# A change to a kernel

A Trainium2 kernel in Tile. Each change is traced through the code before it is run; then its result is given, and at the end why.

## The inputs

From the reference program:

~~~python
D_MODEL = 2048
BATCH = 1
SEQ = 256
DEPTH = 1
D_MIX = D_MODEL
RWKV_HEAD = 64
RWKV_WIDTH = D_MIX // 2
RWKV_HEADS = RWKV_WIDTH // RWKV_HEAD
DECAY_LORA = 64
AAA_LORA = 64
GATE_LORA = 160
GN_EPS = 64e-5
QK_NOPE = 128
QK_ROPE = 64
V_HEAD = 128
MLA_WIDTH = D_MIX - RWKV_WIDTH
MLA_HEADS = MLA_WIDTH // V_HEAD
Q_LORA = 512
KV_LORA = 512
ROPE_THETA = 10000.0
Q_BLOCK = 128
D_FF = 5632
CONV_W = 3
NORM_EPS = 1e-6
NEG_INF = -1e30
IN_SPLITS = (RWKV_WIDTH, RWKV_WIDTH, RWKV_WIDTH, DECAY_LORA, AAA_LORA, GATE_LORA,
             Q_LORA, KV_LORA, QK_ROPE)
D_IN = sum(IN_SPLITS)
RWKV_SHIFT_DIM = 3 * RWKV_WIDTH + DECAY_LORA + AAA_LORA + GATE_LORA
kernel_name = 'hybrid_rwkv7_mla_convglu'
~~~

The reference program's inputs, by name, type and shape:

~~~text
x: float32 [1, 256, 2048]
positions: int32 [1, 256]
attn_norm_g: float32 [1, 2048]
w_in: float32 [1, 2048, 4448]
rwkv_mu: float32 [1, 3360]
rwkv_w0: float32 [1, 1024]
rwkv_w2: float32 [1, 64, 1024]
rwkv_a0: float32 [1, 1024]
rwkv_a2: float32 [1, 64, 1024]
rwkv_g2: float32 [1, 160, 1024]
rwkv_k_k: float32 [1, 1024]
rwkv_k_a: float32 [1, 1024]
rwkv_r_k: float32 [1, 16, 64]
rwkv_gn_w: float32 [1, 1024]
rwkv_gn_b: float32 [1, 1024]
mla_q_norm_g: float32 [1, 512]
mla_w_uq: float32 [1, 512, 1536]
mla_kv_norm_g: float32 [1, 512]
mla_w_ukv: float32 [1, 512, 2048]
w_out: float32 [1, 2048, 2048]
ffn_norm_g: float32 [1, 2048]
ffn_w_gate: float32 [1, 2048, 5632]
ffn_w_up: float32 [1, 2048, 5632]
ffn_conv_w: float32 [1, 3, 5632]
ffn_conv_b: float32 [1, 5632]
ffn_w_down: float32 [1, 5632, 2048]
final_norm_g: float32 [2048]
~~~

## The kernel

This version passes the check below.

~~~python
import math
from contextlib import ExitStack
import numpy as np
import concourse.bass as bass
import concourse.tile as tile
from concourse import mybir
from concourse._compat import with_exitstack
F32 = mybir.dt.float32
F32R = mybir.dt.float32r
BF16 = mybir.dt.bfloat16
I32 = mybir.dt.int32
AF = mybir.ActivationFunctionType
ALU = mybir.AluOpType
AX = mybir.AxisListType
P = 128
T = 256
DM = 2048
KT = DM // P
F = 5632
NFT = F // P
NIN = 35
EPS = 1e-6
GN_EPS = 64e-5
EXPH = math.exp(-0.5)
SC = 192.0 ** -0.5
MAGIC = 12582912.0
VOFF = {}
_o = 0
for _n, _w in (("ag", 16), ("mu", 27), ("w0", 8), ("a0", 8), ("kk", 8), ("ka", 8), ("rk", 8),
               ("qg", 4), ("kvg", 4), ("fg", 16), ("c0", NFT), ("c1", NFT), ("c2", NFT), ("cb", NFT)):
    VOFF[_n] = _o
    _o += _w
NVEC = _o
C_ID, C_MK, C_CAUS, C_BLK, C_INVF, C_SGN, NCST = 0, 128, 256, 384, 386, 387, 388
def _two_pi_parts():
    from fractions import Fraction
    tp = Fraction(314159265358979323846264338327950288419716939937510, 10 ** 50) * 2
    out = []
    for lsb in (9, 21, 33):
        c = Fraction(int(tp * 2 ** lsb), 2 ** lsb)
        out.append(float(c))
        tp -= c
    c3r = Fraction(out[2]) + tp
    return out[0], out[1], out[2], float(c3r), float(tp)
@with_exitstack
def hybrid_layer(ctx: ExitStack, tc: tile.TileContext, a: dict, out: bass.AP):
    nc = tc.nc
    V, S, PE = nc.vector, nc.scalar, nc.tensor
    PSUM = bass.MemoryType.PSUM
    sb = ctx.enter_context(tc.tile_pool(name="sb", bufs=1))
    ps = ctx.enter_context(tc.tile_pool(name="ps", bufs=1, space=PSUM))
    dr = ctx.enter_context(tc.tile_pool(name="dr", bufs=1, space=bass.MemoryType.DRAM))
    uid = [0]
    def nm(s):
        uid[0] += 1
        return f"{s}{uid[0]}"
    NT2, NAT, NS4, NRAW, NHI, NLO, NMM, NCH, NT1 = 3, 2, 21, 3, 3, 3, 3, 3, 5
    def s4(dt=F32, n="s4"):
        return sb.tile([P, 1024], dt, tag="s4", name=nm(n), bufs=NS4)
    def sv(n):
        return sb.tile([P, 1024], F32, tag="sv", name=nm(n), bufs=3)
    def a8(n, dt=F32R):
        return sb.tile([P, 8, T], dt, tag="a8", name=nm(n), bufs=4)
    def hl4(n):
        return a8(n).rearrange("p (k s) t -> p k s t", s=2)
    def t1(n, w=T, dt=F32):
        return sb.tile([P, 260], dt, tag="t1", name=nm(n), bufs=NT1)[:, :w]
    def t2(n, w=T, dt=F32):
        return sb.tile([P, 384], dt, tag="t2", name=nm(n), bufs=NT2)[:, :w]
    def st(n, w):
        return sb.tile([P, 32], F32, tag="st", name=nm(n), bufs=8)[:, :w]
    def mm(n="mm"):
        return ps.tile([P, 512], F32, tag="mm", name=nm(n), bufs=NMM)
    def ch(n="ch"):
        return ps.tile([P, 512], F32, tag="ch", name=nm(n), bufs=NCH)
    def at(n="at"):
        return ps.tile([P, 512], F32, tag="at", name=nm(n), bufs=NAT)
    def con(shape, n, dt=F32):
        return sb.tile(shape, dt, name=n, bufs=1)
    pad = con([P, 8], "pad")
    nc.gpsimd.memset(pad, 0.0)
    xT = a["xT"]
    xs_ = [hl4("x") for _ in range(4)]
    pad2 = con([P, 8], "pad2")
    nc.gpsimd.memset(pad2, 0.0)
    vec = con([P, NVEC], "vec")
    cst = con([P, NCST], "cst")
    def vv(name, i, rows=slice(0, P)):
        return vec[rows, VOFF[name] + i:VOFF[name] + i + 1]
    ident = cst[:, C_ID:C_ID + P]
    gmask = cst[:, C_MK:C_MK + P]
    blk2 = cst[:, C_BLK:C_BLK + 2]
    nc.scalar.dma_start(vec, a["vec"])
    def piece(src, dst=None, eng=None):
        raw = sb.tile([P, 1024], F32, tag="raw", name=nm("raw"), bufs=NRAW)
        last_w[0] = nc.sync.dma_start(raw, src).ins
        if dst is None:
            hi = sb.tile([P, 1024], F32R, tag="hi", name=nm("hi"), bufs=NHI)
            lo = sb.tile([P, 1024], F32R, tag="lo", name=nm("lo"), bufs=NLO)
        else:
            hi, lo = (dst.rearrange("p k t -> p (k t)")[:, q * 1024:(q + 1) * 1024] for q in range(2))
        S.copy(hi, raw)
        sub = (eng or V).tensor_tensor(lo, raw, hi.bitcast(F32), ALU.subtract).ins
        if eng is None:
            last_lo[0] = sub
        return hi, lo
    def xsplit(g):
        raw = s4(n="xraw").rearrange("p (k t) -> p k t", k=4)
        nc.sync.dma_start(raw, xT[:, g * 4:(g + 1) * 4, :])
        for j in range(4):
            k = g * 4 + j
            h = xs_[g][:, j, 0, :]
            S.activation(h, raw[:, j, :], AF.Copy, scale=vv("ag", k))
            last_x[0] = V.scalar_tensor_tensor(xs_[g][:, j, 1, :], raw[:, j, :], vv("ag", k),
                                               h.bitcast(F32), ALU.mult, ALU.subtract).ins
        return raw
    last_w, last_lo, last_x = [None], [None], [None]
    pend = []
    def flush(every=False):
        now = [f for n, f in pend if n == 0 or every]
        pend[:] = [(n - 1, f) for n, f in pend if n > 0 and not every]
        for f in now:
            f()
    def prod_b(acc, pieces, act, kt0, n, first, last):
        hi, lo = pieces
        for j in range(n):
            PE.matmul(acc, hi[:, j * P:(j + 1) * P], act(kt0 + j), start=first and j == 0, stop=False,
                      skip_group_check=True)
        for j in range(n):
            PE.matmul(acc[:, :T], lo[:, j * P:(j + 1) * P], act(kt0 + j)[:, 0, :], start=False,
                      stop=last and j == n - 1, skip_group_check=True)
    def joined(dst, acc, scale, rows=slice(0, P)):
        S.copy(dst, acc[rows, T:])
        V.tensor_tensor(dst, acc[rows, :T], dst, ALU.add)
        V.tensor_tensor(dst, dst, scale[rows], ALU.mult)
    def prod_a(accs, pieces, act_hi, act_lo, kt0, n, first, last, tbs=(0, 1)):
        hi, lo = pieces
        for j in range(n):
            wh, wl = hi[:, j * 512:(j + 1) * 512], lo[:, j * 512:(j + 1) * 512]
            for tb in tbs:
                ah = act_hi(kt0 + j)[:, tb * P:(tb + 1) * P]
                al = act_lo(kt0 + j)[:, tb * P:(tb + 1) * P]
                PE.matmul(accs[tb], ah, wh, start=first and j == 0, stop=False)
                PE.matmul(accs[tb], ah, wl, start=False, stop=False)
                PE.matmul(accs[tb], al, wh, start=False, stop=last and j == n - 1)
    x_hl = lambda k: xs_[k // 4][:, k % 4, :, :]
    def in_tile(i, pf=mm):
        acc = pf()
        for h in range(2):
            eng = nc.gpsimd if h and 17 <= i < 25 else None
            prod_b(acc, piece(a["win"][i, h], eng=eng), x_hl, h * 8, 8, h == 0, h == 1)
        flush()
        return acc
    def rsqrt(src, scale, eps, w, eng=None, part=None):
        e = eng or nc.gpsimd
        m, y, t = st("rm", w), st("ry", w), st("rt", w)
        if part is None:
            e.tensor_scalar(m, src, 0.5 * scale, 0.5 * eps, ALU.mult, ALU.add)
        else:
            e.tensor_scalar(part, part, 0.5 * scale, 0.5 * eps, ALU.mult, ALU.add)
            e.tensor_scalar(m, src, 0.5 * scale, part, ALU.mult, ALU.add)
        e.tensor_scalar(y.bitcast(I32), m.bitcast(I32), -0.5, float(0x5f3759df - 2 ** 22 - 2 ** 31), ALU.mult, ALU.add)
        for _ in range(3):
            if e is V and w == 1:
                V.scalar_tensor_tensor(t, y, m, y, ALU.mult, ALU.mult)
            else:
                e.tensor_tensor(t, y, y, ALU.mult)
                e.tensor_tensor(t, t, m, ALU.mult)
            if e is V:
                V.scalar_tensor_tensor(y, t, -1.5, y, ALU.add, ALU.mult)
            else:
                e.tensor_scalar(t, t, -1.5, None, ALU.add)
                e.tensor_tensor(y, y, t, ALU.mult)
        return y
    def bcast(rs, dst, pf=ch, tf=t1):
        pb = pf("rsb")
        for tb in range(2):
            dg = tf("dg", P)
            V.tensor_scalar(dg, ident, rs[:, tb:tb + 1], None, ALU.mult)
            PE.matmul(pb[:, tb * P:(tb + 1) * P], ones, dg, start=True, stop=True)
        return V.tensor_copy(dst, pb[:, :T]).ins
    def sq_acc(pss, sq, first, last):
        for tb in range(2):
            PE.matmul(pss[tb][:, 0:2], sq[:, tb * P:(tb + 1) * P], ones[:, 0:2], start=first, stop=last)
    def sq_rs(pss, n):
        m = st("ssm", 2)
        for tb in range(2):
            V.tensor_copy(m[:, tb:tb + 1], pss[tb][:, 0:1])
        return rsqrt(m, 1.0 / n, EPS, 2)
    cosR = con([P, T], "cosR")
    sinR = con([P, T], "sinR")
    def rope_tables():
        rp = [t2("rp", 384) for _ in range(3)]
        wide = s4(n="rw")
        posi = s4(n="rposi")[:, 0:T]
        nc.gpsimd.dma_start(posi.bitcast(I32), a["pos"].broadcast_to([P, T]))
        c1, c2, c3, c3r, c4r = _two_pi_parts()
        tpi = 2.0 * math.pi
        ang, k0, kh, lo = (wide[:, i * T:(i + 1) * T] for i in range(4))
        w, sn, cn = (u[:, :T] for u in rp)
        with tc.issue_after(last_x[0]):
            V.tensor_copy(ang, posi.bitcast(I32))
        V.tensor_scalar(ang, ang, cst[:, C_INVF:C_INVF + 1], None, ALU.mult)
        def rnd(dst, src, scale):
            V.tensor_scalar(dst, src, scale, MAGIC, ALU.mult, ALU.add)
            V.tensor_scalar(dst, dst, MAGIC, None, ALU.subtract)
        def fms(k, c, x=ang, o=ang):
            V.scalar_tensor_tensor(o, k, -c, x, ALU.mult, ALU.add)
        e24, e12 = 2.0 ** 24, 2.0 ** 12
        rnd(k0, ang, 1.0 / (tpi * e24))
        fms(k0, c1 * e24)
        fms(k0, c2 * e24)
        rnd(kh, ang, 1.0 / (tpi * e12))
        fms(kh, c1 * e12)
        fms(kh, c2 * e12)
        fms(k0, c3 * e24)
        V.tensor_scalar(lo, kh, c3r * e12, None, ALU.mult)
        V.scalar_tensor_tensor(lo, k0, c4r * e24, lo, ALU.mult, ALU.add)
        V.tensor_tensor(w, ang, lo, ALU.subtract)
        rnd(w, w, 1.0 / tpi)
        fms(w, c1)
        fms(w, c2)
        V.tensor_tensor(ang, ang, lo, ALU.subtract)
        fms(w, c3r)
        V.tensor_scalar(ang, ang, 3.1415925, -3.1415925, ALU.min, ALU.max)
        S.activation(sinR, ang, AF.Sin, scale=cst[:, C_SGN:C_SGN + 1])
        S.activation(cn, ang, AF.Sin, scale=0.5)
        S.activation(cn, cn, AF.Square)
        V.tensor_scalar(cosR, cn, -2.0, 1.0, ALU.mult, ALU.add)
    def sigmoid_(t, rows=slice(0, P)):
        S.activation(t[rows], t[rows], AF.Tanh, scale=0.5)
        V.tensor_scalar(t[rows], t[rows], 0.5, 0.5, ALU.mult, ALU.add)
    ones = con([P, P], "ones")
    nc.gpsimd.memset(ones, 1.0)
    wps = at("wps")
    for _ in range(20):
        PE.matmul(wps[:, :P], ones, ones, start=True, stop=True)
    hb = [con([P, 260], f"hb{i}") for i in range(2)]
    for u in hb:
        nc.gpsimd.memset(u[:, 0:2], 0.0)
    hbn = [0]
    def hbuf():
        hbn[0] += 1
        return hb[hbn[0] % 2][:, 0:258]
    early = s4(n="early")
    cmask = early[:, 3 * T:4 * T]
    nc.gpsimd.memset(cmask, 1.0)
    nc.gpsimd.memset(cmask.rearrange("p (c t) -> p c t", t=64)[:, :, 0:1], 0.0)
    warm = st("warm", 2)
    S.activation(warm, ones[:, 0:2], AF.Sin)
    acc0 = [mm(), mm(), at()]
    pcs = {}
    wt0 = (0, 25, 26)
    ssx = st("ssx", 4)
    kacc = {}
    def sums(h):
        for tb in range(2):
            t, o = s4(n="xt"), h * 2 + tb
            nc.sync.dma_start(t, a["x"][tb * P:(tb + 1) * P, h * 1024:(h + 1) * 1024])
            S.activation(t, t, AF.Square, accum_out=ssx[:, o:o + 1])
    with tc.manual_schedule(engines={mybir.EngineType.SP}):
        for g in range(4):
            xsplit(g)
            if g == 0:
                nc.scalar.dma_start(cst, a["cst"])
            if g % 2 == 0:
                for i in range(2):
                    pcs[i, g // 2] = piece(a["win"][wt0[i], g // 2])
            for i in range(2):
                hl = tuple(u[:, (g % 2) * 512:(g % 2 + 1) * 512] for u in pcs[i, g // 2])
                prod_b(acc0[i], hl, x_hl, g * 4, 4, g == 0, g == 3)
        for h in range(2):
            prod_b(acc0[2], piece(a["win"][26, h]), x_hl, h * 8, 8, h == 0, h == 1)
        sums(0)
        kacc[0] = in_tile(1)
        dve0 = last_lo[0]
        sums(1)
        kacc[1] = in_tile(2, ch)
        rsB = sb.tile([P, T], F32, tag="rsB", name="rsB", bufs=1)
        V.tensor_tensor(ssx[:, 0:2], ssx[:, 0:2], ssx[:, 2:4], ALU.add)
        bcast(rsqrt(ssx[:, 0:2], 1.0 / DM, EPS, 2, V), rsB)
        kacc[2] = in_tile(3, ch)
        rope_tables()
        lora = s4(n="lora")
        nc.sync.dma_start(lora, a["lora"])
    om_mu = con([P, 27], "om_mu")
    nkk = con([P, 8], "nkk")
    hkk = con([P, 8], "hkk")
    hka = con([P, 8], "hka")
    om_ka = con([P, 8], "om_ka")
    hw0 = con([P, 16], "hw0")
    brk = con([P, 8, 2], "brk")
    with tc.issue_after(dve0):
        V.tensor_scalar(om_mu, vec[:, VOFF["mu"]:VOFF["mu"] + 27], -1.0, 1.0, ALU.mult, ALU.add)
        V.tensor_scalar(nkk, vec[:, VOFF["kk"]:VOFF["kk"] + 8], -1.0, None, ALU.mult)
        V.tensor_scalar(hkk, vec[:, VOFF["kk"]:VOFF["kk"] + 8], 0.5, None, ALU.mult)
        V.tensor_scalar(hka, vec[:, VOFF["ka"]:VOFF["ka"] + 8], 0.5, None, ALU.mult)
        V.tensor_scalar(om_ka, vec[:, VOFF["ka"]:VOFF["ka"] + 8], -0.5, 1.0, ALU.mult, ALU.add)
        V.tensor_scalar(hw0, vec[:, VOFF["w0"]:VOFF["w0"] + 16], 0.5, None, ALU.mult)
        V.tensor_tensor(brk, vec[:, VOFF["rk"]:VOFF["rk"] + 8].unsqueeze(2).broadcast_to([P, 8, 2]),
                        blk2.unsqueeze(1).broadcast_to([P, 8, 2]), ALU.mult)
    cmb = con([P, 3 * P], "cmb", BF16)
    nc.gpsimd.memset(cmb[:, P:2 * P], 0.0)
    idb = con([P, P], "idb", BF16)
    with tc.issue_after(dve0):
        for b in (0, 2):
            V.tensor_copy(cmb[:, b * P:(b + 1) * P], cst[:, C_CAUS:C_CAUS + P])
        V.tensor_copy(idb, ident)
    def shifted(acc, i, rows=slice(0, P), dst=None):
        h = hbuf()[:, 1:258]
        joined(h[rows, 1:257], acc, rsB, rows)
        o = t1("sh") if dst is None else dst
        S.activation(o[rows], h[rows, 1:257], AF.Copy, scale=om_mu[rows, i:i + 1])
        V.scalar_tensor_tensor(o[rows], h[rows, 0:256], vv("mu", i, rows), o[rows], ALU.mult, ALU.add)
        return o
    sg1 = con([P, T], "sg1")
    sg2 = con([P, T], "sg2")
    kpe = [con([P, T], f"kpe{h}") for h in range(2)]
    for h in range(2):
        nc.gpsimd.memset(kpe[h], 0.0)
    wa = shifted(acc0[0], 0, dst=early[:, 2 * T:3 * T])
    S.activation(wa[0:64], wa[0:64], AF.Tanh)
    shifted(acc0[1], 25, dst=sg1)
    sigmoid_(sg1)
    AR = [s4(n="AR").rearrange("p (g c s t) -> p g c s t", g=2, c=4, s=2) for _ in range(4)]
    BK = [s4(n="BK").rearrange("p (g c s t) -> p g c s t", g=2, c=4, s=2) for _ in range(4)]
    PC = con([P, 8, 4], "PC")
    def kv_(pp, g):
        return BK[pp][:, g, :, 0, :]
    def bv_(pp, g):
        return BK[pp][:, g, :, 1, :]
    def decay(pp):
        tw, ta, pi = (s4(n=u)[:, 0:2 * T] for u in ("tw", "ta", "pi"))
        pw, pa = ch("lw"), ch("la")
        for g in range(2):
            p = pp * 2 + g
            cs = slice(g * T, (g + 1) * T)
            for rows, dst in ((slice(0, 64), pw), (slice(64, 128), pa)):
                PE.matmul(dst[:, cs], lora[rows, p * P:(p + 1) * P], wa[rows], start=g == 0, stop=True,
                          skip_group_check=True)
        for g in range(2):
            p = pp * 2 + g
            cs = slice(g * T, (g + 1) * T)
            S.activation(tw[:, cs], pw[:, cs], AF.Tanh, bias=hw0[:, p:p + 1], scale=0.5)
            S.activation(ta[:, cs], pa[:, cs], AF.Tanh, bias=hw0[:, 8 + p:9 + p], scale=0.5)
        S.activation(tw, tw, AF.Copy, bias=0.5, scale=0.5)
        for g in range(2):
            cs = slice(g * T, (g + 1) * T)
            V.tensor_tensor_scan(tw[:, cs], cmask, tw[:, cs], 0.0, ALU.mult, ALU.add)
        S.activation(pi, tw, AF.Exp, scale=EXPH)
        S.activation(AR[pp][:, :, :, 1, :], tw.rearrange("p (g c t) -> p g c t", g=2, t=64), AF.Exp, scale=-EXPH)
        for g in range(2):
            p = pp * 2 + g
            cs = slice(g * T, (g + 1) * T)
            ta4, pi4 = (u[:, cs].rearrange("p (c t) -> p c t", c=4) for u in (ta, pi))
            V.scalar_tensor_tensor(bv_(pp, g), ta4, 1.0, pi4, ALU.add, ALU.mult)
            S.activation(ta[:, cs], ta[:, cs], AF.Identity, bias=om_ka[:, p:p + 1], scale=hka[:, p:p + 1])
            V.tensor_tensor(kv_(pp, g), ta4, pi4, ALU.mult)
        V.tensor_copy(PC[:, pp * 2:pp * 2 + 2, :], AR[pp][:, :, :, 1, 63])
    acc = acc0[2]
    kraw, ksw = early[:, 0:T], early[:, T:2 * T]
    joined(kraw[0:64], acc, rsB, slice(0, 64))
    shifted(acc, 26, rows=slice(64, 96), dst=sg2)
    sigmoid_(sg2, slice(64, 96))
    nc.gpsimd.dma_start(kraw[64:128], kraw[0:64])
    for j in range(4):
        nc.gpsimd.dma_start(ksw[j * 32:(j + 1) * 32], kraw[(j ^ 1) * 32 % 64:(j ^ 1) * 32 % 64 + 32])
    V.tensor_tensor(kraw, kraw, cosR, ALU.mult)
    V.tensor_tensor(ksw, ksw, sinR, ALU.mult)
    for h in range(2):
        hs = slice(h * 64, h * 64 + 64)
        V.tensor_tensor(kpe[h][hs], kraw[hs], ksw[hs], ALU.add)
    DP = (0, 0, 2, 4)
    ssP = ch("ssP")
    for p in range(8):
        pp, g = p // 2, p % 2
        for q in range(4):
            if DP[q] == p:
                decay(q)
        acc = kacc[p] if p in kacc else in_tile(1 + p)
        k = shifted(acc, 1 + p)
        kc = k.rearrange("p (c t) -> p c t", t=64)
        sq = t1("ksq")
        S.activation(sq, k, AF.Square, scale=vv("kk", p))
        def key_ss(p=p, sq=sq):
            for w in range(2):
                PE.matmul(ssP[:, w * 16 + p * 2:w * 16 + p * 2 + 2], sq[:, w * P:(w + 1) * P], blk2,
                          start=True, stop=True)
        pend.append((0, key_ss))
        V.scalar_tensor_tensor(AR[pp][:, g, :, 0, 1:64], kc[:, :, 1:64], nkk[:, p:p + 1],
                               AR[pp][:, g, :, 1, 0:63], ALU.mult, ALU.mult)
        V.tensor_scalar(AR[pp][:, g, :, 0, 0:1], kc[:, :, 0:1], nkk[:, p:p + 1], None, ALU.mult)
        V.tensor_tensor(kv_(pp, g), kc, kv_(pp, g), ALU.mult)
        V.scalar_tensor_tensor(bv_(pp, g), kc, hkk[:, p:p + 1], bv_(pp, g), ALU.mult, ALU.mult)
    mtok = con([P, 32], "mtok")
    Mp = con([P, 32], "Mp")
    def key_norms():
        mt0 = st("mt0", 32)
        for h in range(2):
            for r in range(2):
                V.tensor_scalar(mt0[h * 64:h * 64 + 64].rearrange("p (w r q) -> p w r q", w=2, r=2)[:, :, r, :],
                                ssP[r * 64:r * 64 + 64, 0:32].rearrange("p (w q h) -> p w q h", w=2, h=2)[:, :, :, h],
                                1e-24, None, ALU.max)
        V.reciprocal(mtok, mt0)
    def key_norms_p():
        pmt = ch("pmt")
        PE.transpose(pmt[0:32, 0:P], mtok, ident)
        for pb in range(4):
            V.tensor_copy(Mp[pb * 32:(pb + 1) * 32, :], pmt[0:32, pb * 32:(pb + 1) * 32])
    pend.append((0, key_norms))
    BKt = []
    G1 = [[] for _ in range(4)]
    dL = dr.tile([P, 32, 32], F32, name="dL")
    dLv = dL.rearrange("(h b c p) i t -> b c i h p t", h=2, b=2, c=4)
    boP = ch("boP")
    bon = con([64, 64], "bon")
    for p in range(8):
        pp, g = p // 2, p % 2
        acc = in_tile(9 + p)
        if p == 0:
            pend.append((0, key_norms_p))
        r = shifted(acc, 9 + p)
        rc = r.rearrange("p (c t) -> p c t", t=64)
        V.tensor_tensor(AR[pp][:, g, :, 1, :], rc, AR[pp][:, g, :, 1, :], ALU.mult)
        pr = t1("pr")
        V.tensor_tensor(pr.rearrange("p (c t) -> p c t", c=4), kv_(pp, g), AR[pp][:, g, :, 1, :], ALU.mult)
        def bonus(p=p, pr=pr):
            for w in range(2):
                PE.matmul(boP[:, w * 16 + p * 2:w * 16 + p * 2 + 2], pr[:, w * P:(w + 1) * P], brk[:, p, :],
                          start=True, stop=True)
        def gram(p=p, pp=pp):
            hf = p // 4
            e0 = (pp % 2) * 2
            for c in range(4):
                if pp % 2 == 0:
                    G1[c].append(s4(n="G1").rearrange("p (e t) -> p e t", e=8))
            for w in range(2):
                pg = [ch("pg") for _ in range(2)]
                for r in range(2):
                    for gg in range(2):
                        o = (r * 2 + gg) * P
                        for h in range(2):
                            hs = slice(h * 64, h * 64 + 64)
                            PE.matmul(pg[h][:, o:o + P], BK[pp][hs, gg, w * 2 + r, :, :],
                                      AR[pp][hs, gg, w * 2 + r, :, :], start=o == 0, stop=True,
                                      skip_group_check=True)
                for h in range(2):
                    for r in range(2):
                        V.tensor_tensor(G1[w * 2 + r][hf][:, h * 4 + e0:h * 4 + e0 + 2, :],
                                        pg[h][:, r * T:(r + 1) * T].rearrange("p (q t) -> p q t", q=2),
                                        gmask.unsqueeze(1).broadcast_to([P, 2, P]), ALU.mult)
            if pp % 2 == 1:
                for c in range(4):
                    for b in range(2):
                        r0 = 64 + b * 32
                        for h in range(2):
                            nc.sync.dma_start(dLv[b, c, :, h, hf * 4:hf * 4 + 4, :],
                                              G1[c][hf][r0:r0 + 32, h * 4:h * 4 + 4, b * 32:(b + 1) * 32])
            for c in range(3):
                if pp == 0:
                    BKt.append(s4(n="BKt").rearrange("p (a t) -> p a t", a=8))
                pt = ch("pt")
                for gg in range(2):
                    PE.transpose(pt[:, gg * P:(gg + 1) * P],
                                 BK[pp][:, gg, c, :, :].rearrange("p s t -> p (s t)"), ident)
                S.copy(BKt[c][:, pp * 2:pp * 2 + 2, :], pt[:, 0:T].rearrange("p (a t) -> p a t", a=2))
        pend.append((0, bonus))
        if g == 1:
            pend.append((0, gram))
    def bonus_rows():
        for r in range(2):
            V.tensor_copy(bon[:, r * 32:r * 32 + 32], boP[r * 64:r * 64 + 64, 0:32])
    pend.append((0, bonus_rows))
    TT = con([P, 32, 64], "TT")
    T11 = []
    Lps = []
    def solve_load():
        Lps.append(sv("Lp").rearrange("p (i t) -> p i t", i=32))
        nc.sync.dma_start(Lps[0], dL)
    def solve():
        Lp = Lps[0]
        Tq = sv("Tq").rearrange("p (s t) -> p s t", s=32)
        tm = t1("tm")
        nc.gpsimd.memset(Tq, 0.0)
        nc.gpsimd.memset(Tq.rearrange("p s t -> p (s t)")[:, 0:1024:33], 1.0)
        nc.gpsimd.memset(TT, 0.0)
        V.tensor_tensor(Lp, Lp, Mp.unsqueeze(1).broadcast_to([P, 32, 32]), ALU.mult)
        for i in range(31):
            n, m = i + 1, 31 - i
            tv = tm[:, 0:n * m].rearrange("p (s t) -> p s t", s=n)
            V.tensor_tensor(tv, Tq[:, 0:n, i:i + 1].broadcast_to([P, n, m]),
                            Lp[:, i:i + 1, i + 1:32].broadcast_to([P, n, m]), ALU.mult)
            V.tensor_tensor(Tq[:, 0:n, i + 1:32], Tq[:, 0:n, i + 1:32], tv, ALU.add)
        dT = dr.tile([P, 32, 32], F32, name="dT")
        nc.sync.dma_start(dT, Tq)
        tp = sv("tp").rearrange("p (s t) -> p s t", s=32)
        V.tensor_copy(tp, Tq.rearrange("p s t -> p t s"))
        dU = dr.tile([2, 32, 32, 32], F32, name="dU")
        for h in range(2):
            T11.append(sv("T11").rearrange("p (q s) -> p q s", q=32))
        for h in range(2):
            nc.sync.dma_start(dU[h], tp[h * 64:h * 64 + 32])
        for h in range(2):
            nc.sync.dma_start(T11[h][64:96], dU[h].rearrange("q s t -> s q t"))
        for h in range(2):
            for b in range(2):
                k0 = h * 64 + b * 32
                nc.sync.dma_start(TT[k0:k0 + 32, :, b * 32:(b + 1) * 32], dT[k0:k0 + 32].rearrange("q s t -> s q t"))
    pend.append((0, solve_load))
    pend.append((1, solve))
    UV = [s4(n="UV").rearrange("p (e t) -> p e t", e=8) for _ in range(4)]
    for c in range(4):
        nc.gpsimd.memset(UV[c][64:128], 0.0)
    for pp in range(4):
        vt = []
        for g in range(2):
            vt.append(shifted(in_tile(17 + pp * 2 + g), 17 + pp * 2 + g))
        pt = ch("pv")
        for g in range(2):
            for w in range(2):
                PE.transpose(pt[:, (g * 2 + w) * P:(g * 2 + w + 1) * P], vt[g][:, w * P:(w + 1) * P], ident)
        ptv = pt.rearrange("p (g w t) -> p g w t", g=2, w=2)
        for w in range(2):
            for r in range(2):
                S.copy(UV[w * 2 + r][0:64, pp * 2:pp * 2 + 2, :], ptv[r * 64:r * 64 + 64, :, w, :])
    RT = sv("RT").rearrange("p (q s) -> p q s", q=32)
    for qh in range(2):
        pr_ = ch("pR")
        for q in range(16):
            qq = qh * 16 + q
            for h in range(2):
                o0 = h * 64 + 32
                PE.matmul(pr_[o0:o0 + 32, q * 32:(q + 1) * 32], G1[qq // 8][qq % 8 // 4][64:96, h * 4 + qq % 4, 32:64],
                          T11[h][64:96, qq, :], start=True, stop=True, tile_position=(64, o0))
        for h in range(2):
            o0 = h * 64 + 32
            V.tensor_tensor(RT[o0:o0 + 32, qh * 16:(qh + 1) * 16, :],
                            pr_[o0:o0 + 32].rearrange("p (q s) -> p q s", q=16),
                            mtok[o0:o0 + 32, qh * 16:(qh + 1) * 16].unsqueeze(2).broadcast_to([32, 16, 32]), ALU.mult)
    for qh in range(2):
        pr_ = ch("pT")
        for h in range(2):
            r0, o0 = h * 64 + 32, h * 64
            for q in range(16):
                qq = qh * 16 + q
                PE.matmul(pr_[o0:o0 + 32, q * 32:(q + 1) * 32], RT[r0:r0 + 32, qq, :],
                          TT[r0:r0 + 32, qq, 32:64], start=True, stop=True, tile_position=(r0, o0))
        for h in range(2):
            o0 = h * 64
            V.tensor_copy(TT[o0:o0 + 32, qh * 16:(qh + 1) * 16, 32:64],
                          pr_[o0:o0 + 32].rearrange("p (q s) -> p q s", q=16))
    yt = [sv("yt") for _ in range(2)]
    ST = [con([P, 4, P], f"ST{hf}") for hf in range(2)]
    for hf in range(2):
        nc.gpsimd.memset(ST[hf], 0.0)
    XB = [sb.tile([P, 512], F32, tag="xs", name=nm("XB"), bufs=2).rearrange("p (a t) -> p a t", a=4) for _ in range(2)]
    for hf in range(2):
        nc.gpsimd.memset(XB[hf], 0.0)
    HS = (slice(0, 64), slice(64, 128))
    ylast = [None] * 4
    def chunk(c):
        w, r = c // 2, c % 2
        rs_ = HS[r]
        for hf in range(2):
            px = ch("px")
            py = ch("py")
            def pairs(dst, terms):
                for n, term in enumerate(terms):
                    for a_ in range(4):
                        p = hf * 4 + a_
                        for h in range(2):
                            lhsT, rhs = term(p, a_, h)
                            PE.matmul(dst[HS[h], a_ * 64:(a_ + 1) * 64], lhsT, rhs,
                                      start=n == 0 and a_ == 0, stop=True, skip_group_check=True)
            def state(s):
                return lambda p, a_, h: (AR[p // 2][:, p % 2, c, s, :], ST[hf][:, a_, HS[h]])
            def local(s):
                return lambda p, a_, h: (G1[c][hf][:, h * 4 + a_, s * 64:s * 64 + 64], UV[c][:, p, HS[h]])
            pairs(px, ([state(0)] if c > 0 else []) + [local(0)])
            for h in range(2):
                V.tensor_tensor(XB[hf][HS[h], :, HS[h]], px[HS[h], 0:256].rearrange("p (a v) -> p a v", a=4),
                                mtok[HS[h], c * 8 + hf * 4:c * 8 + hf * 4 + 4].unsqueeze(2).broadcast_to([64, 4, 64]),
                                ALU.mult)
            pu = px[:, 256:512]
            pairs(pu, [lambda p, a_, h: (TT[:, c * 8 + p, :], XB[hf][:, a_, HS[h]])])
            for h in range(2):
                (S.copy if h else V.tensor_copy)(UV[c][64:128, hf * 4:hf * 4 + 4, HS[h]],
                                                 pu[HS[h]].rearrange("p (a v) -> p a v", a=4))
            if c < 3:
                pS = ch("pS")
                pairs(pS, [lambda p, a_, h: (BKt[c][:, p, HS[h]], UV[c][:, p, HS[h]])])
            pairs(py, ([state(1)] if c > 0 else []) + [local(1)])
            if c < 3:
                for h in range(2):
                    hs = HS[h]
                    sv = ST[hf][hs, :, hs]
                    pSv = pS[hs, 0:256].rearrange("p (a v) -> p a v", a=4)
                    pcb = PC[hs, hf * 4:hf * 4 + 4, c:c + 1].broadcast_to([64, 4, 64])
                    if c > 0:
                        V.tensor_tensor(sv, pSv, sv, ALU.add)
                        V.tensor_tensor(sv, sv, pcb, ALU.mult)
                    else:
                        V.tensor_tensor(sv, pSv, pcb, ALU.mult)
            for h in range(2):
                yv = yt[w][rs_, hf * 512:(hf + 1) * 512].rearrange("p (a h v) -> p a h v", a=4, h=2)
                ylast[c] = S.copy(yv[:, :, h, :], py[HS[h], 0:256].rearrange("p (a v) -> p a v", a=4)).ins
    def group_norm(w):
        y = yt[w]
        y3 = y.rearrange("p (h v) -> p h v", h=16)
        mu = st("gmu", 16)
        V.tensor_reduce(mu, y3, AX.X, ALU.add)
        V.tensor_scalar(mu, mu, 1.0 / 64, None, ALU.mult)
        V.tensor_tensor(y3, y3, mu.unsqueeze(2).broadcast_to([P, 16, 64]), ALU.subtract)
        sq = sv("gsq")
        S.activation(sq, y, AF.Square)
        va = st("gva", 16)
        V.tensor_reduce(va, sq.rearrange("p (h v) -> p h v", h=16), AX.X, ALU.add)
        rv = rsqrt(va, 1.0 / 64, GN_EPS, 16)
        V.tensor_tensor(y3, y3, rv.unsqueeze(2).broadcast_to([P, 16, 64]), ALU.mult)
        V.tensor_tensor(y, y, gnwb[0], ALU.mult)
        V.tensor_tensor(y, y, gnwb[1], ALU.add)
        bq = bon.rearrange("p (r w a h) -> p r w a h", r=2, w=2, h=2)
        for r in range(2):
            V.tensor_tensor(sq[HS[r]].rearrange("p (a h v) -> p a h v", a=8, h=2),
                            UV[w * 2 + r][0:64].rearrange("p a (h v) -> p a h v", h=2),
                            bq[:, r, w, :, :].unsqueeze(3).broadcast_to([64, 8, 2, 64]), ALU.mult)
        V.tensor_tensor(y, y, sq, ALU.add)
        for j in range(2):
            pg = ch("pgate")
            cs = slice(j * 512, (j + 1) * 512)
            PE.matmul(pg, sg1[:, w * P:(w + 1) * P], g2a[:, cs], start=True, stop=False)
            PE.matmul(pg, sg2[64:96, w * P:(w + 1) * P], g2b[64:96, cs], start=False, stop=True)
            V.tensor_tensor(y[:, cs], y[:, cs], pg, ALU.mult)
        for j in range(2):
            pt = ch("pyT")
            for k in range(4):
                PE.transpose(pt[:, k * P:(k + 1) * P], y[:, (j * 4 + k) * P:(j * 4 + k + 1) * P], ident)
            hv = yhi[0][j][:, :, w * P:(w + 1) * P]
            pv = pt.rearrange("p (k t) -> p k t", k=4)
            S.copy(hv, pv)
            V.tensor_tensor(ylo[0][j][:, :, w * P:(w + 1) * P], pv, hv.bitcast(F32), ALU.subtract)
    for c in range(4):
        chunk(c)
    cl, rrs, rrB = [], [], []
    def latent(x, gname, post):
        c_ = [s4(F32R, "cl").rearrange("p (k s t) -> p k s t", k=2, s=2) for _ in range(2)]
        ssum = t2("css")
        for j in range(4):
            acc = in_tile(27 + x * 4 + j)
            cr = t2("cr")
            joined(cr, acc, rsB)
            if j == 0:
                S.activation(ssum, cr, AF.Square)
            else:
                sq = t2("csq")
                S.activation(sq, cr, AF.Square)
                V.tensor_tensor(ssum, ssum, sq, ALU.add)
            h_, l_ = (c_[j // 2][:, j % 2, q, :] for q in range(2))
            S.activation(h_, cr, AF.Copy, scale=vv(gname, j))
            V.scalar_tensor_tensor(l_, cr, vv(gname, j), h_.bitcast(F32), ALU.mult, ALU.subtract)
        pss = at("pss")
        for tb in range(2):
            PE.matmul(pss[:, tb * 2:tb * 2 + 2], ssum[:, tb * P:(tb + 1) * P], ones[:, 0:2], start=True, stop=True)
        m = st("ssm", 2)
        V.tensor_copy(m, pss[:, 0:4:2])
        rr = con([P, 2], f"rr{x}")
        V.tensor_scalar(rr, rsqrt(m, 1.0 / 512, EPS, 2), post, None, ALU.mult)
        rb = con([P, T], f"rrB{x}")
        bcast(rr, rb, at, t2)
        rrs.append(rr)
        rrB.append(rb)
        cl.append(c_)
    latent(0, "qg", SC)
    latent(1, "kvg", 1.0)
    flush(True)
    qr = s4(n="qr").rearrange("p (h t) -> p h t", h=4)
    qs = sv("qs").rearrange("p (h t) -> p h t", h=4)
    qn, kn = a8("qn", F32), a8("kn", F32)
    vm = [s4(n="vm") for _ in range(2)]
    def y_hl(t, half, k):
        return t[1][:, k, :] if half else t[0][k // 4][:, k % 4, :]
    def up_b(src, i, x, dsts):
        pcs = piece(src[i])
        for j in range(2):
            acc = mm()
            prod_b(acc, (pcs[0][:, j * 512:(j + 1) * 512], pcs[1][:, j * 512:(j + 1) * 512]),
                   lambda k: cl[x][k // 2][:, k % 2, :, :], 0, 4, True, True)
            joined(dsts[j], acc, rrB[x])
    for i in range(4, 6):
        up_b(a["wuq"], i, 0, [qr[:, (i - 4) * 2 + j, :] for j in range(2)])
    for j in range(4):
        nc.gpsimd.dma_start(qs[j * 32:(j + 1) * 32], qr[(j ^ 1) * 32:(j ^ 1) * 32 + 32])
    V.tensor_tensor(qr, qr, cosR.unsqueeze(1).broadcast_to([P, 4, T]), ALU.mult)
    V.tensor_tensor(qs, qs, sinR.unsqueeze(1).broadcast_to([P, 4, T]), ALU.mult)
    V.tensor_tensor(qr, qr, qs, ALU.add)
    g2a = s4(n="g2a")
    g2b = s4(n="g2b")
    gnwb = [s4(n=n) for n in ("gnw", "gnb")]
    with tc.issue_after(ylast[1]):
        for t, n in zip(gnwb, ("gnw", "gnb")):
            nc.scalar.dma_start(t, a[n].broadcast_to([P, 1024]))
        nc.scalar.dma_start(g2a, a["g2"][0:P])
        nc.scalar.dma_start(g2b[64:96], a["g2"][P:160])
    yhi = [[s4(F32R, "yhi").rearrange("p (k t) -> p k t", k=4) for _ in range(2)], a8("yhi")]
    ylo = [[s4(F32R, "ylo").rearrange("p (k t) -> p k t", k=4) for _ in range(2)], a8("ylo")]
    for cc in range(2):
        accs = [mm() for _ in range(2)]
        for i in range(2):
            prod_a(accs, piece(a["wuv"][cc, i]), lambda k: cl[1][k // 2][:, k % 2, 0, :],
                   lambda k: cl[1][k // 2][:, k % 2, 1, :],
                   i * 2, 2, i == 0, i == 1)
        for tb in range(2):
            S.activation(vm[tb][:, cc * 512:(cc + 1) * 512], accs[tb], AF.Copy, scale=rrs[1][:, tb:tb + 1])
    soft = {}
    def scores(h):
        psc = at("psc")
        pe_ = t2("pexp", 384)
        mx, sm = st("mx", 2), st("sm", 2)
        PE.matmul(psc[:, 0:3 * P], idb, cmb, start=True, stop=True)
        for qb in range(2):
            nk = (qb + 1) * P
            ks = slice(qb * P, qb * P + nk)
            qsl = slice(qb * P, (qb + 1) * P)
            PE.matmul(psc[:, ks], qn[:, h, qsl], kn[:, h, 0:nk], start=False, stop=True,
                      skip_group_check=True)
            PE.matmul(psc[:, ks], qr[:, h // 2, qsl], kpe[h % 2][:, 0:nk], start=False, stop=True,
                      skip_group_check=True)
        for qb in range(2):
            ks = slice(qb * P, qb * P + (qb + 1) * P)
            V.tensor_reduce(mx[:, qb:qb + 1], psc[:, ks], AX.X, ALU.max, negate=True)
            S.activation(pe_[:, ks], psc[:, ks], AF.Exp, bias=mx[:, qb:qb + 1], accum_out=sm[:, qb:qb + 1])
        V.reciprocal(sm, sm)
        for qb in range(2):
            ks = slice(qb * P, qb * P + (qb + 1) * P)
            V.tensor_scalar(pe_[:, ks], pe_[:, ks], sm[:, qb:qb + 1], None, ALU.mult)
        soft[h] = pe_
    def attend(h):
        pe_ = soft.pop(h)
        pT = sb.tile([P, 512], F32, tag="xs", name=nm("pT"), bufs=2)
        ptp = ch("ptp")
        for b in range(3):
            PE.transpose(ptp[:, b * P:(b + 1) * P], pe_[:, b * P:(b + 1) * P], ident)
        S.copy(pT[:, 0:3 * P], ptp[:, 0:3 * P])
        po = ch("po")[:, :T]
        PE.matmul(po, vm[0][:, h * P:(h + 1) * P], pT[:, 0:T], start=True, stop=False)
        PE.matmul(po[:, P:T], vm[1][:, h * P:(h + 1) * P], pT[:, T:T + P], start=False, stop=True)
        S.copy(yhi[1][:, h, :], po)
        V.tensor_tensor(ylo[1][:, h, :], po, yhi[1][:, h, :].bitcast(F32), ALU.subtract)
    for i in range(4):
        up_b(a["wuq"], i, 0, [qn[:, i * 2 + j, :] for j in range(2)])
        up_b(a["wuk"], i, 1, [kn[:, i * 2 + j, :] for j in range(2)])
    def heads(*hs):
        for h in hs:
            scores(h)
            if h > 0:
                attend(h - 1)
    group_norm(0)
    heads(0, 1)
    group_norm(1)
    heads(2, 3)
    x1 = []
    def load_x1(c):
        t = s4(n="x1").rearrange("p (b n) -> p b n", b=2)
        with tc.issue_after(last_w[0]):
            nc.sync.dma_start(t, a["x"][:, c * 512:(c + 1) * 512].rearrange("(b p) n -> p b n", p=P))
        x1.append(t)
    ssf = st("ssf", 8)
    for half in range(2):
        if half == 1:
            attend(7)
            zs = [hl4("z") for _ in range(4)]
        for c in range(4):
            accs = [mm() for _ in range(2)]
            for i in range(4):
                if half == 0 and i == 2:
                    load_x1(c)
                    heads(4 + c)
                prod_a(accs, piece(a["wout"][half, c, i]), lambda k: y_hl(yhi, half, k),
                       lambda k: y_hl(ylo, half, k), i * 2, 2, i == 0, i == 3)
            for tb in range(2):
                V.tensor_tensor(x1[c][:, tb, :], x1[c][:, tb, :], accs[tb], ALU.add)
            if half == 1:
                for tb in range(2):
                    scr = sb.tile([P, 512], F32, tag="xs", name=nm("scr"), bufs=2)
                    S.activation(scr, x1[c][:, tb, :], AF.Square, accum_out=ssf[:, tb * 4 + c:tb * 4 + c + 1])
                for j in range(2):
                    pt = ch("pxT").rearrange("p (k t) -> p k t", k=2)
                    for k in range(2):
                        for tb in range(2):
                            o = (j * 2 + k) * P
                            PE.transpose(pt[:, k, tb * P:(tb + 1) * P], x1[c][:, tb, o:o + P], ident)
                    for k in range(2):
                        kt = c * 4 + j * 2 + k
                        hv = zs[c][:, j * 2 + k, 0, :]
                        S.activation(hv, pt[:, k, :], AF.Copy, scale=vv("fg", kt))
                        V.scalar_tensor_tensor(zs[c][:, j * 2 + k, 1, :], pt[:, k, :], vv("fg", kt),
                                               hv.bitcast(F32), ALU.mult, ALU.subtract)
    ss2 = st("ss2f", 2)
    V.tensor_reduce(ss2, ssf.rearrange("p (b c) -> p b c", b=2), AX.X, ALU.add)
    rs2B = sb.tile([P, T], F32, tag="rsB", name="rs2B", bufs=1)
    bcast(rsqrt(ss2, 1.0 / DM, EPS, 2), rs2B)
    z_hl = lambda k: zs[k // 4][:, k % 4, :, :]
    fgb = [None, None]
    ssn = st("ssn", 8)
    def final(tb):
        part = st("part", 1)
        V.tensor_reduce(part, ssn[:, tb * 4:tb * 4 + 3], AX.X, ALU.add)
        rs3 = rsqrt(ssn[:, tb * 4 + 3:tb * 4 + 4], 1.0 / DM, EPS, 1, V, part)
        for c in (3, 0, 1, 2):
            xc = x1[c][:, tb, :]
            if c == 3:
                V.scalar_tensor_tensor(xc, xc, rs3, fgb[1][:, 512:1024], ALU.mult, ALU.mult)
            elif c == 1:
                V.tensor_scalar(xc, xc, rs3, None, ALU.mult)
            else:
                S.activation(xc, xc, AF.Copy, scale=rs3)
            nc.sync.dma_start(out[tb * P:(tb + 1) * P, c * 512:(c + 1) * 512], xc)
    f0 = 0
    for blk, nf in enumerate((24, 20)):
        hh = [s4(F32R, "hh").rearrange("p (k t) -> p k t", k=4) for _ in range(nf // 4)]
        hl = [s4(F32R, "hl").rearrange("p (k t) -> p k t", k=4) for _ in range(nf // 4)]
        for fi in range(nf):
            f = f0 + fi
            accs = []
            for gu in range(2):
                acc = mm()
                for h in range(2):
                    prod_b(acc, piece(a["wgu"][f, gu, h]), z_hl, h * 8, 8, h == 0, h == 1)
                accs.append(acc)
            gt = hbuf()
            joined(gt[:, 2:258], accs[0], rs2B)
            cv = t1("cv")
            S.activation(cv, gt[:, 2:258], AF.Identity, bias=vv("cb", f), scale=vv("c2", f))
            V.scalar_tensor_tensor(cv, gt[:, 1:257], vv("c1", f), cv, ALU.mult, ALU.add)
            V.scalar_tensor_tensor(cv, gt[:, 0:256], vv("c0", f), cv, ALU.mult, ALU.add)
            S.activation(cv, cv, AF.Silu)
            up = t1("up")
            joined(up, accs[1], rs2B)
            V.tensor_tensor(up, up, cv, ALU.mult)
            hv = hh[fi // 4][:, fi % 4, :]
            S.copy(hv, up)
            V.tensor_tensor(hl[fi // 4][:, fi % 4, :], up, hv.bitcast(F32), ALU.subtract)
        if blk == 1:
            for i in range(2):
                fgb[i] = s4(n="fgb")
                with tc.issue_after(last_w[0]):
                    nc.sync.dma_start(fgb[i], a["fng"][:, i * 1024:(i + 1) * 1024].broadcast_to([P, 1024]))
        h_hi = lambda k: hh[k // 4][:, k % 4, :]
        h_lo = lambda k: hl[k // 4][:, k % 4, :]
        n = nf // 2
        held = []
        for c in range(4):
            accs = [mm() for _ in range(2)]
            for i in range(n - (4 if blk == 1 and c == 3 else 0)):
                prod_a(accs, piece(a["wdn"][c, f0 // 2 + i]), h_hi, h_lo, i * 2, 2, i == 0, i == n - 1)
                if blk == 1 and i == 2:
                    q = n - 4 + c
                    held.append((q, piece(a["wdn"][3, f0 // 2 + q], a8("wt"))))
            for tb in range(2):
                if blk == 1 and c == 3:
                    for i, pc in held:
                        prod_a(accs, pc, h_hi, h_lo, i * 2, 2, False, i == n - 1, (tb,))
                xc = x1[c][:, tb, :]
                V.tensor_tensor(xc, xc, accs[tb], ALU.add)
                if blk == 0:
                    continue
                o = tb * 4 + c
                scr = sb.tile([P, 512], F32, tag="xs", name=nm("scr"), bufs=2)
                S.activation(scr, xc, AF.Square, accum_out=ssn[:, o:o + 1])
                if c < 3:
                    V.tensor_tensor(xc, xc, fgb[c // 2][:, (c % 2) * 512:(c % 2 + 1) * 512], ALU.mult)
                else:
                    final(tb)
        f0 += nf
def _consts():
    c = np.zeros((P, NCST), np.float32)
    c[:, C_ID:C_ID + P] = np.eye(P)
    i = np.arange(P)[:, None] % 64
    t = np.arange(64)[None, :]
    c[:, C_MK:C_MK + 64] = i < t
    c[:, C_MK + 64:C_MK + 128] = i <= t
    qq, kk = np.arange(P)[:, None], np.arange(P)[None, :]
    c[:, C_CAUS:C_CAUS + P] = np.where(qq >= kk, 0.0, -1e30)
    c[0:64, C_BLK] = 1.0
    c[64:128, C_BLK + 1] = 1.0
    inv = (10000.0 ** (-np.arange(32, dtype=np.float64) / 32)).astype(np.float32)
    c[:, C_INVF] = np.tile(inv, 4)
    c[:, C_SGN] = np.repeat([-1.0, 1.0, -1.0, 1.0], 32)
    return c
def pack(inp):
    f = {k: np.asarray(v) for k, v in inp.items()}
    o = {}
    x = f["x"][0]
    o["x"] = x
    o["xT"] = x.T.reshape(KT, P, T).transpose(1, 0, 2)
    w = f["w_in"][0]
    z = lambda *s: np.zeros(s, np.float32)
    R, K_, V_ = w[:, 0:1024], w[:, 1024:2048], w[:, 2048:3072]
    W_, A_, G_ = w[:, 3072:3136], w[:, 3136:3200], w[:, 3200:3360]
    CQ, CKV, KPE = w[:, 3360:3872], w[:, 3872:4384], w[:, 4384:4448]
    cols = np.concatenate([W_, A_, K_, R, V_, G_[:, :128], KPE, G_[:, 128:], z(DM, 32), CQ, CKV], 1)
    o["win"] = cols.reshape(2, 8, P, NIN, P).transpose(3, 0, 2, 1, 4).reshape(NIN, 2, P, 1024)
    mu = f["rwkv_mu"][0]
    mur = np.concatenate([mu[3072:3200], mu[1024:2048], mu[0:1024], mu[2048:3072], mu[3200:3328],
                          z(64), mu[3328:3360], z(32)])
    vec = [f["attn_norm_g"][0], mur, f["rwkv_w0"][0], f["rwkv_a0"][0], f["rwkv_k_k"][0], f["rwkv_k_a"][0],
           f["rwkv_r_k"][0].reshape(-1), f["mla_q_norm_g"][0], f["mla_kv_norm_g"][0], f["ffn_norm_g"][0],
           f["ffn_conv_w"][0, 0], f["ffn_conv_w"][0, 1], f["ffn_conv_w"][0, 2], f["ffn_conv_b"][0]]
    o["vec"] = np.concatenate(vec).reshape(NVEC, P).T
    o["lora"] = np.concatenate([f["rwkv_w2"][0], f["rwkv_a2"][0]], 0)
    o["g2"] = f["rwkv_g2"][0]
    o["gnw"], o["gnb"] = f["rwkv_gn_w"], f["rwkv_gn_b"]
    o["pos"] = f["positions"].astype(np.int32).reshape(1, T)
    def btiles(m):
        n = m.shape[1] // P
        return m.reshape(4, P, n // 2, 2, P).transpose(2, 1, 3, 0, 4).reshape(n // 2, P, 1024)
    uq = f["mla_w_uq"][0].reshape(512, 8, 192)
    o["wuq"] = btiles(np.concatenate([uq[:, :, :128].reshape(512, 1024), uq[:, :, 128:].reshape(512, 512)], 1))
    ukv = f["mla_w_ukv"][0].reshape(512, 8, 256)
    o["wuk"] = btiles(ukv[:, :, :128].reshape(512, 1024))
    def atiles(m):
        k, n = m.shape[0] // P, m.shape[1] // 512
        return m.reshape(k // 2, 2, P, n, 512).transpose(3, 0, 2, 1, 4).reshape(n, k // 2, P, 1024)
    o["wuv"] = atiles(ukv[:, :, 128:].reshape(512, 1024))
    o["wout"] = np.stack([atiles(f["w_out"][0][i * 1024:(i + 1) * 1024]) for i in range(2)])
    gu = np.stack([f["ffn_w_gate"][0], f["ffn_w_up"][0]])
    o["wgu"] = gu.reshape(2, 2, 8, P, NFT, P).transpose(4, 0, 1, 3, 2, 5).reshape(NFT, 2, 2, P, 1024)
    o["wdn"] = atiles(f["ffn_w_down"][0])
    o["fng"] = f["final_norm_g"][None]
    o["cst"] = _consts()
    return {k: np.ascontiguousarray(v) for k, v in o.items()}
def kernel(**inputs):
    import concourse.bacc as bacc
    from concourse.bass_utils import run_bass_kernel_spmd
    nc = bacc.Bacc("TRN2", target_bir_lowering=False, num_devices=1)
    arrays, aps = {}, {}
    for name, arr in pack(inputs).items():
        arrays[f"in_{name}"] = arr
        aps[name] = nc.dram_tensor(f"in_{name}", arr.shape, mybir.dt.from_np(arr.dtype), kind="ExternalInput").ap()
    out = nc.dram_tensor("out_0", (T, DM), F32, kind="ExternalOutput").ap()
    with tile.TileContext(nc, schedule_with_timeline_sim=True) as tc:
        hybrid_layer(tc, aps, out)
    r = run_bass_kernel_spmd(nc, [arrays], core_ids=[0])
    return r.results[0]["out_0"].reshape(1, T, DM)
~~~

## The check

Each version is built for the chip and then run in the instruction-level simulator with its race detector on. The run must end, and the outputs must be finite and agree with the reference within bounds. A version can fail by a data race, a semaphore race, a deadlock, NaN or inf, wrong values, a read of memory that it has not written, or a refusal by the build. The simulator fills memory that was never written with NaN and refuses most reads of bytes that still belong to an earlier tile. Tile gives a tile its slot at its first write; tiles of one tag take their slots in the order in which the code first writes them, while other ready work may be reordered; a deadlock over slots is found when the kernel is built. The race detector takes semaphore waits and drains, with what follows from them, as order. Queue order serves between TensorE's matmuls and transposes, except in the row-tile case below; on another engine it does not order a compute instruction's write after an earlier compute instruction's read, whatever the distance. It also counts as data races, when nothing orders them, two engines on one PSUM bank and 32-partition quadrant, reads included; two matmuls from different row tiles of one tiling mode into one bank and quadrant; and two Pool instructions in which different Q7 cores both read or both write the same 16 partitions, the cores being counted from each operand's start partition. A wait on an engine's compute instruction covers its earlier compute instructions. Most reads of SBUF or PSUM bytes last written under another tensor's name are refused, padding included.

## Change 1, to the kernel above

~~~diff
--- before.py
+++ after.py
@@ -129,10 +129,21 @@
         for j in range(n):
             PE.matmul(acc[:, :T], lo[:, j * P:(j + 1) * P], act(kt0 + j)[:, 0, :], start=False,
                       stop=last and j == n - 1, skip_group_check=True)
-    def joined(dst, acc, scale, rows=slice(0, P)):
-        S.copy(dst, acc[rows, T:])
-        V.tensor_tensor(dst, acc[rows, :T], dst, ALU.add)
-        V.tensor_tensor(dst, dst, scale[rows], ALU.mult)
+    def prod_c(acc, pieces, act, kt0, n, first, last):
+        hi, lo = pieces
+        for j in range(n):
+            for s in range(2):
+                PE.matmul(acc[:, :T], hi[:, j * P:(j + 1) * P], act(kt0 + j)[:, s, :],
+                          start=first and j == 0 and s == 0, stop=False)
+        for j in range(n):
+            PE.matmul(acc[:, :T], lo[:, j * P:(j + 1) * P], act(kt0 + j)[:, 0, :], start=False,
+                      stop=last and j == n - 1)
+    def joined(dst, acc, scale):
+        S.copy(dst, acc[:, T:])
+        V.tensor_tensor(dst, acc[:, :T], dst, ALU.add)
+        V.tensor_tensor(dst, dst, scale, ALU.mult)
+    def scaled(dst, acc, scale, rows=slice(0, P)):
+        V.tensor_tensor(dst, acc[rows, :T], scale[rows], ALU.mult)
     def prod_a(accs, pieces, act_hi, act_lo, kt0, n, first, last, tbs=(0, 1)):
         hi, lo = pieces
         for j in range(n):
@@ -148,7 +159,7 @@
         acc = pf()
         for h in range(2):
             eng = nc.gpsimd if h and 17 <= i < 25 else None
-            prod_b(acc, piece(a["win"][i, h], eng=eng), x_hl, h * 8, 8, h == 0, h == 1)
+            prod_c(acc, piece(a["win"][i, h], eng=eng), x_hl, h * 8, 8, h == 0, h == 1)
         flush()
         return acc
     def rsqrt(src, scale, eps, w, eng=None, part=None):
@@ -268,17 +279,17 @@
                     pcs[i, g // 2] = piece(a["win"][wt0[i], g // 2])
             for i in range(2):
                 hl = tuple(u[:, (g % 2) * 512:(g % 2 + 1) * 512] for u in pcs[i, g // 2])
-                prod_b(acc0[i], hl, x_hl, g * 4, 4, g == 0, g == 3)
+                prod_c(acc0[i], hl, x_hl, g * 4, 4, g == 0, g == 3)
         for h in range(2):
-            prod_b(acc0[2], piece(a["win"][26, h]), x_hl, h * 8, 8, h == 0, h == 1)
+            prod_c(acc0[2], piece(a["win"][26, h]), x_hl, h * 8, 8, h == 0, h == 1)
         sums(0)
         kacc[0] = in_tile(1)
         dve0 = last_lo[0]
         sums(1)
         kacc[1] = in_tile(2, ch)
         rsB = sb.tile([P, T], F32, tag="rsB", name="rsB", bufs=1)
-        V.tensor_tensor(ssx[:, 0:2], ssx[:, 0:2], ssx[:, 2:4], ALU.add)
-        bcast(rsqrt(ssx[:, 0:2], 1.0 / DM, EPS, 2, V), rsB)
+        nc.gpsimd.tensor_tensor(ssx[:, 0:2], ssx[:, 0:2], ssx[:, 2:4], ALU.add)
+        bcast(rsqrt(ssx[:, 0:2], 1.0 / DM, EPS, 2), rsB)
         kacc[2] = in_tile(3, ch)
         rope_tables()
         lora = s4(n="lora")
@@ -308,7 +319,7 @@
         V.tensor_copy(idb, ident)
     def shifted(acc, i, rows=slice(0, P), dst=None):
         h = hbuf()[:, 1:258]
-        joined(h[rows, 1:257], acc, rsB, rows)
+        scaled(h[rows, 1:257], acc, rsB, rows)
         o = t1("sh") if dst is None else dst
         S.activation(o[rows], h[rows, 1:257], AF.Copy, scale=om_mu[rows, i:i + 1])
         V.scalar_tensor_tensor(o[rows], h[rows, 0:256], vv("mu", i, rows), o[rows], ALU.mult, ALU.add)
@@ -359,7 +370,7 @@
         V.tensor_copy(PC[:, pp * 2:pp * 2 + 2, :], AR[pp][:, :, :, 1, 63])
     acc = acc0[2]
     kraw, ksw = early[:, 0:T], early[:, T:2 * T]
-    joined(kraw[0:64], acc, rsB, slice(0, 64))
+    scaled(kraw[0:64], acc, rsB, slice(0, 64))
     shifted(acc, 26, rows=slice(64, 96), dst=sg2)
     sigmoid_(sg2, slice(64, 96))
     nc.gpsimd.dma_start(kraw[64:128], kraw[0:64])
@@ -515,14 +526,17 @@
         vt = []
         for g in range(2):
             vt.append(shifted(in_tile(17 + pp * 2 + g), 17 + pp * 2 + g))
-        pt = ch("pv")
-        for g in range(2):
+        def values(pp=pp, vt=vt):
+            pt = ch("pv")
+            for g in range(2):
+                for w in range(2):
+                    PE.transpose(pt[:, (g * 2 + w) * P:(g * 2 + w + 1) * P], vt[g][:, w * P:(w + 1) * P], ident)
+            ptv = pt.rearrange("p (g w t) -> p g w t", g=2, w=2)
             for w in range(2):
-                PE.transpose(pt[:, (g * 2 + w) * P:(g * 2 + w + 1) * P], vt[g][:, w * P:(w + 1) * P], ident)
-        ptv = pt.rearrange("p (g w t) -> p g w t", g=2, w=2)
-        for w in range(2):
-            for r in range(2):
-                S.copy(UV[w * 2 + r][0:64, pp * 2:pp * 2 + 2, :], ptv[r * 64:r * 64 + 64, :, w, :])
+                for r in range(2):
+                    S.copy(UV[w * 2 + r][0:64, pp * 2:pp * 2 + 2, :], ptv[r * 64:r * 64 + 64, :, w, :])
+        pend.append((0, values))
+    flush(True)
     RT = sv("RT").rearrange("p (q s) -> p q s", q=32)
     for qh in range(2):
         pr_ = ch("pR")
@@ -648,7 +662,7 @@
         for j in range(4):
             acc = in_tile(27 + x * 4 + j)
             cr = t2("cr")
-            joined(cr, acc, rsB)
+            scaled(cr, acc, rsB)
             if j == 0:
                 S.activation(ssum, cr, AF.Square)
             else:
@@ -683,9 +697,9 @@
         pcs = piece(src[i])
         for j in range(2):
             acc = mm()
-            prod_b(acc, (pcs[0][:, j * 512:(j + 1) * 512], pcs[1][:, j * 512:(j + 1) * 512]),
+            prod_c(acc, (pcs[0][:, j * 512:(j + 1) * 512], pcs[1][:, j * 512:(j + 1) * 512]),
                    lambda k: cl[x][k // 2][:, k % 2, :, :], 0, 4, True, True)
-            joined(dsts[j], acc, rrB[x])
+            scaled(dsts[j], acc, rrB[x])
     for i in range(4, 6):
         up_b(a["wuq"], i, 0, [qr[:, (i - 4) * 2 + j, :] for j in range(2)])
     for j in range(4):
~~~

### Trace

1. Hunks, in order.
- `prod_c` is new: every product lands in `acc[:, :T]`, without `skip_group_check`. `joined` loses `rows`. `scaled` is one Vector multiply from PSUM.
- `in_tile`, the `acc0` products and `up_b` move to `prod_c` (tags mm, ch, at).
- The `ssx` add and its `rsqrt` move from Vector to Pool (tag st).
- `shifted`, `kraw`, `cr` and `up_b` move to `scaled`.
- The value transposes become a pended `values` closure (tags ch, t1; tiles `UV`), with a `flush(True)` after the loop.

2. Does `prod_c` compute the same sum? Before, `hi` met `act(k)` as [P, 2, 256] and filled 512 columns: hi·xhi on the left, hi·xlo on the right. `lo`·xhi was added on the left, and `joined` added the halves. Now s=0 and s=1 both go to columns 0..255, then `lo` with `[:, 0, :]`. The same three terms appear for every k, in one fp32 accumulator. Operand types are unchanged (F32R on both sides), the output is 256 fp32 wide within one bank, and the shapes agree at [128, 128] by [128, 256].

3. Are start and stop right? For `in_tile`: h=0, j=0, s=0 has start True; s=1 has start False. Through h=0 j=7 and h=1 j=0 nothing restarts. The last is the `lo` matmul with h=1, j=7, stop True. For `acc0[i]`: g=0 starts, g=1 and g=2 have neither flag, g=3 stops at j=3. For `up_b`, `first` and `last` are both True with n=4: one start and one stop. The PSUM page of the Trainium skill says that a starting matmul clears the bits of its whole bank in the written quadrants, so a second open group in that bank would lose its sum. `acc0[0]`, `acc0[1]` and `acc0[2]` are separate [P, 512] tiles, one bank each, and each bank has exactly one group. All the matmuls of a group name the same region, so a group check has nothing to object to.

4. Does any reader still touch `acc[:, T:]`, now unwritten for these tiles? `joined` reads it. Its remaining calls are `joined(gt[:, 2:258], accs[0], rs2B)` and `joined(up, accs[1], rs2B)`, whose accumulators come from `prod_b` on `wgu`, which writes 512 columns. `shifted` reads through `scaled` as `acc[rows, :T]`; `kraw`, `cr` and `dsts[j]` do too. No NaN from that half. None of the remaining `joined` calls passes `rows`, so the shorter signature holds.

5. Is `scaled` legal? Its inputs are one PSUM operand and one SBUF operand, with output in SBUF. Two PSUM tensor inputs would be trouble; there is only one. For tile 26, rows 64:96 apply to acc, `rsB` and hb, all starting at partition 64. For `kraw`, rows 0:64 give [64, 256] on all three. `qr[:, j, :]` and `kn[:, j, :]` are F32 [128, 256].

6. Does the hb buffer keep its zero column? `h` is `hbuf()[:, 1:258]`, so `h[.., 1:257]` is hb columns 2..257, and the shift reads `h[.., 0:256]`, hb columns 1..256. Column 1 is covered by the memset of `u[:, 0:2]`. The first write now comes from Vector instead of ScalarE. Its earlier readers two uses back are `S.activation` and Vector `scalar_tensor_tensor`. A same-engine write after read needs a wait as well; these are tracked tiles, accessed by plain slices, with no critical section, so the dependency is recorded and given its semaphore. Bank sharing shrinks: where `scaled` replaces `joined`, ScalarE no longer reads acc.

7. Pool arithmetic on `ssx`: its columns 0..3 are written by `S.activation(... accum_out=ssx[:, o:o + 1])` for o = 0, 2 in `sums(0)` as h*2+tb = 0, 1 and in `sums(1)` as 2, 3. All four exist before the add. The operands are SBUF [128, 2]. With e = Pool, `rsqrt` takes the branches `e.tensor_tensor(t, y, y, ..)` and `tensor_scalar(t, t, -1.5, None, ALU.add)`, on SBUF only. The result y has the sign of the Vector branch: (y·y·m − 1.5)·y, three times in both, so the same negative-seed convention ends positive or not identically. Checking this: the seed carries the −2^31 term, hence negative y; each step multiplies by about −1 with m = half the mean; three flips give positive. Equal on both engines.

8. Are the Pool instructions ordered among the Q7 cores? Each operand starts at partition 0 over 128 partitions, so core k touches 16k..16k+15 in every one, and no other core does. The Vector read of `rs[:, tb:tb + 1]` crosses engines and gets a wait. The st tiles stay rm, ry, rt in the same order, 8 slots. The manual schedule names only SP, so Pool may place these anywhere their inputs permit; no earlier Pool work waits on `rsB`.

9. Early ch slots: kacc[1], rsb, kacc[2] fill three, and `decay(0)` needs `lw` and `la`. Could `la` wait for ever? kacc[1] is released by the multiply in `shifted(acc, 2)`, which needs hb and `rsB`, neither behind decay. The t1 order sh, ksq, sh, ksq, sh fits five slots up to p=2. The new release needs one reader instead of two, so no new cycle arises.

10. The deferred `values`. After the p loop, pend holds bonus, gram, bonus_rows, solve_load at 0 and solve at 1. `in_tile(17)` runs the first four; `in_tile(18)` runs solve. `values(0)` is then pended and run inside `in_tile(19)`, before its `shifted`. `values(1)` runs in 21, `values(2)` in 23, `values(3)` in `flush(True)`. Defaults `pp=pp, vt=vt` bind each trip. `vt` is a fresh list each time.

11. t1 slots: sh17, tm, sh18, sh19, sh20 make five; sh21 needs one of them freed, and sh17 is freed by the transposes of `values(0)`, which wait only for sh17, sh18 and a ch bank. Between pairs, `in_tile` takes mm only, so the ch order stays pv, pv, pv, pv, pR. No cycle.

12. Are `UV` rows 0..63 complete before `local(s)` reads them? `flush(True)` precedes RT and every `chunk(c)`, so the copies for pp=3 are traced before the readers. T11 is appended by solve in `in_tile(18)`, before pR. The later `flush(True)` after `latent` finds an empty list. The sv order is untouched.

13. Weighing: no fault found. The riskiest new access is the acc read in `scaled`, with the upper half unwritten; `acc[rows, :T]` closes it. The late `values` writes to `UV` are closed by `flush(True)` before RT. The forecast is that the version passes.

Verdict before the run: it passes the check (chance of passing: 91 in 100).

### Result

The version passed the check.

## Why change 1 passed

A near version read memory that it had not written, or went out of bounds:

~~~text
RuntimeError: Attempt to read data for sbuf tensor UV280_1918 (id: 259) accessed memory that's potentially conflicting with
  - xt44_405 (line 59, id: 53)
~~~

From that version to this one:

~~~diff
--- before.py
+++ after.py
@@ -318,10 +318,6 @@
             V.tensor_copy(cmb[:, b * P:(b + 1) * P], cst[:, C_CAUS:C_CAUS + P])
         V.tensor_copy(idb, ident)
-    cmask = t1("cmask")
-    nc.gpsimd.memset(cmask, 1.0)
-    nc.gpsimd.memset(cmask.rearrange("p (c t) -> p c t", t=64)[:, :, 0:1], 0.0)
     def shifted(acc, i, rows=slice(0, P), dst=None):
-        h = t1("h", 257)
-        nc.gpsimd.memset(h[rows, 0:1], 0.0)
+        h = hbuf()[:, 1:258]
         scaled(h[rows, 1:257], acc, rsB, rows)
         o = t1("sh") if dst is None else dst
@@ -374,5 +370,5 @@
         V.tensor_copy(PC[:, pp * 2:pp * 2 + 2, :], AR[pp][:, :, :, 1, 63])
     acc = acc0[2]
-    kraw, ksw = t1("kraw"), t1("ksw")
+    kraw, ksw = early[:, 0:T], early[:, T:2 * T]
     scaled(kraw[0:64], acc, rsB, slice(0, 64))
     shifted(acc, 26, rows=slice(64, 96), dst=sg2)
@@ -541,4 +537,5 @@
                     S.copy(UV[w * 2 + r][0:64, pp * 2:pp * 2 + 2, :], ptv[r * 64:r * 64 + 64, :, w, :])
         pend.append((0, values))
+    flush(True)
     RT = sv("RT").rearrange("p (q s) -> p q s", q=32)
     for qh in range(2):
~~~

The change could most easily have broken at the value rows of `UV`. The transposes and copies into `UV[...][0:64, pp * 2:pp * 2 + 2, :]` are now in a closure that only a flush runs. `in_tile(19)`, `in_tile(21)` and `in_tile(23)` run those for pp = 0, 1 and 2. No `in_tile` follows pp = 3 before the chunks, so only the added `flush(True)` before `RT` runs `values(3)` ahead of `local(s)`, which reads `UV[c][:, p, HS[h]]` over all 128 partitions.

The near version lacks that line. Its next flush would come in `in_tile(27)`, inside `latent`, after `chunk(0)` to `chunk(3)` are traced. When the chunks read p = 6 and 7, rows 0 to 63 of `UV` had no write. Tile orders accesses as traced, so it cannot move a later-traced write ahead of that read. The message fits: a read of `UV280_1918` meets bytes last written as `xt44_405`, an s4 tile from `sums` whose slot `UV` inherited. It names no column; p = 6 and 7 follow from the code. The deciding rule, a refused read of bytes that still belong to an earlier tile, comes from the check and the message.

The sums keep their value up to rounding, because `prod_c` adds the same three terms and starts each bank's one group once.

The trace in hindsight. The forecast was right. Steps 10 and 12 decided it: they placed `values(3)` in `flush(True)`, ahead of the chunk reads. Step 13 ranked the `acc` read in `scaled` as riskiest and `UV` second; the near run shows `UV` was the place that broke. One false detail, step 7: "for o = 0, 2 in `sums(0)`". With `o = h * 2 + tb`, `sums(0)` writes 0 and 1, and `sums(1)` writes 2 and 3. The pass settles the slot doubts of steps 9 and 11 at build, and the single-group sums of step 3 in the simulator. A chip was not run.

To carry over. When work that fills a tile is put into a deferred closure, find the flush that runs the last trip's closure and check that it is traced before the first read of that tile.
